# A change to a kernel

A Trainium2 kernel in raw Bass. Each change is traced through the code before it is run; then its result is given, and at the end why.

## The inputs

From the reference program:

~~~python
D_MODEL = 1024
BATCH = 1
SEQ = 1024
DEPTH = 1
CONV_DIM = D_MODEL
CONV_KERNEL = 31
POOL_DIM = D_MODEL
POOL_WINDOWS = (2, 4, 8, 16)
N_POOL_GROUPS = len(POOL_WINDOWS)
POOL_GROUP_DIM = POOL_DIM // N_POOL_GROUPS
POOL_OUT_GROUP_DIM = D_MODEL // N_POOL_GROUPS
D_FF = 2816
FFN_KERNEL = 3
IN_COLS = 2 * CONV_DIM + POOL_DIM + 2 * D_MODEL
EPS = 1e-6
kernel_name = "hybrid_gated_conformer_pool_block"
_drawn_inputs = setup_inputs
def setup_inputs(seed: int = 0) -> dict:
    key = jax.random.key(seed)
    ks = jax.random.split(key, 20)
    f32 = jnp.float32
    nrm = lambda k, shape: jax.random.normal(k, shape, f32)
    L, D = DEPTH, D_MODEL
    return {
        "x": nrm(ks[0], (BATCH, SEQ, D)),
        "w_in": nrm(ks[1], (L, D, IN_COLS)) * D ** -0.5,
        "b_in": nrm(ks[2], (L, IN_COLS)) * 0.02,
        "conv_dw_w": nrm(ks[3], (L, CONV_KERNEL, CONV_DIM)) * CONV_KERNEL ** -0.5,
        "conv_dw_b": nrm(ks[4], (L, CONV_DIM)) * 0.02,
        "conv_ln_g": 1.0 + 0.05 * nrm(ks[5], (L, CONV_DIM)),
        "conv_ln_b": 0.02 * nrm(ks[6], (L, CONV_DIM)),
        "conv_w_out": nrm(ks[7], (L, CONV_DIM, D)) * CONV_DIM ** -0.5,
        "pool_w": nrm(ks[8], (L, N_POOL_GROUPS, POOL_GROUP_DIM, POOL_OUT_GROUP_DIM)) * POOL_GROUP_DIM ** -0.5,
        "pool_scale": 1.0 + 0.05 * nrm(ks[9], (L, D)),
        "mix_w_out": nrm(ks[10], (L, D, D)) * D ** -0.5,
        "norm_mix": 1.0 + 0.05 * nrm(ks[11], (L, D)),
        "ffn_w_up": nrm(ks[12], (L, D, 2 * D_FF)) * D ** -0.5,
        "ffn_dw_w": nrm(ks[13], (L, FFN_KERNEL, 2 * D_FF)) * FFN_KERNEL ** -0.5,
        "ffn_dw_b": nrm(ks[14], (L, 2 * D_FF)) * 0.02,
        "ffn_w_down": nrm(ks[15], (L, D_FF, D)) * D_FF ** -0.5,
        "norm_ffn": 1.0 + 0.05 * nrm(ks[16], (L, D)),
        "norm_final": 1.0 + 0.05 * nrm(ks[17], (D,)),
    }
def setup_inputs(seed=0):
    import zlib
    import numpy as np
    out = dict(_drawn_inputs(seed))
    spreads = {}
    factors = {'b_in': 6.445,
     'conv_dw_b': 4.413,
     'conv_ln_g': 2.858,
     'conv_ln_b': 8.0,
     'ffn_dw_b': 4.066,
     'pool_scale': 3.492,
     'norm_ffn': 2.711}
    for name, (base, spread) in spreads.items():
        noise = np.random.default_rng([zlib.crc32(name.encode()), seed]).standard_normal(out[name].shape)
        drawn = base * np.exp(spread * noise) if base else spread * noise
        out[name] = __import__('jax').numpy.asarray(drawn.astype(out[name].dtype))
    for name, factor in factors.items():
        out[name] = (out[name] * factor).astype(out[name].dtype)
    return out
~~~

## The kernel

This version passes the check below. Parts that the changes do not touch are left out, as marked.

~~~python
EPS = 1e-6
P = 128
SEQ = 1024
HALF = SEQ // 2
PARTS = 4
PART = SEQ // PARTS
DM = 1024
KT = DM // P
TAPS = 31
PHASE = (TAPS + 1) // 2
PAD = PHASE - 1
WINDOWS = (2, 4, 8, 16)
NG = len(WINDOWS)
# ... lines 14 to 16 left out
CH = 8 * P
PLAIN = 2
BLOCK = 4 * HALF
# ... lines 20 to 29 left out
PAIR0 = 2
# ... lines 31 to 33 left out
CHUNK, TURN = {}, {}
# ... lines 35 to 39 left out
N_OUT = 5 * KT
# ... lines 41 to 44 left out
PRODUCTS = ("W11*B11", "S2*T2", "S1*T1", "S3*T3", "W12*B21", "W22*T4", "S4*B22")
NP7 = len(PRODUCTS)
P1, P6, P5, P7, P2, P4, P3 = range(NP7)
GP = KT - PAIR0
GATE_OPS = NP7 * GP
FIRST_GATE = CHUNK["a", PAIR0]
# ... lines 51 to 110 left out
def added_by(t):
    return sum(len(ADDED[q]) for q, _ in GROUPS[:t + 1])
# ... lines 113 to 115 left out
def sums_of(b):
    return sum({D6: 2, D5: 1, D7: 1}.get(q, 0) for q, _, _ in BLOCKS[:b + 1])
# ... lines 118 to 120 left out
LOADS = (
    "b0 b1 x0 u0 u1 even u2 u3 u4 u5 b2 b3 u6 u7 u8 u9 b4 u10 b5 b6 b7 x1 odd u11 u12 u13 u14 b8 u15 b9 u16 "
# ... lines 123 to 126 left out
BY_VECTOR = (
    "u8 u9 u10 a0 a1 u11 u12 u13 w8 u14 u15 w9 u16 u17 w10 a2 a3 w11 u18 u19 u20 u21 u22 u23 a4 w12 w13 a5 w14 "
    "a6 w15 a7 a8 w16 a9 a10 w17 w18 a11 w19 a12 w20 w21 w22 w23 a13 a14 u24 u25 u26 u27 u28 u29 w24 w25 w26 "
    "w27 w28 w29 w30 u30 u31 w31 u32 u33 w32 u34 u35 w33 w34 w35 a15 w36 w37 w38 a16 w39 w40 w41 a17 w42 u36 "
# ... lines 131 to 138 stand in the diff
    from contextlib import ExitStack
    f32, f32r = mybir.dt.float32, mybir.dt.float32r
    ACT = mybir.ActivationFunctionType
    ALU = mybir.AluOpType
# ... lines 143 to 148 left out
    with ctx:
# ... lines 150 to 157 left out
        def sems(*names):
            return [sem(n) for n in names]
        TS = KT * SEQ
        hi_f, h_hi = two_views("hi_f", "h_hi", TS)
        lo_f, h_lo = two_views("lo_f", "h_lo", TS)
        res, res_r = two_views("res", "res_r", TS)
        cv, cv_r = two_views("cv", "cv_r", TS)
        ga, ga_r = two_views("ga", "ga_r", TS)
        raw = sb("raw", 2 * CH)
        w_hi, w_lo = sb("w_hi", 2 * CH, f32r), sb("w_lo", 2 * CH, f32r)
        GLW = 2 * (PAD + HALF)
# ... lines 169 to 176 left out
        def slot(n, a=0, b=SEQ):
            return ps[:, n * SEQ + a:n * SEQ + b]
# ... lines 179 to 202 left out
        sq = [tmp[:, i * GLW:i * GLW + SEQ] for i in range(2)]
        def sq2(t):
            return sq[1][:, t % 2 * HALF:(t % 2 + 1) * HALF]
        def up_kept(t, s):
            return t[:, 6 * SEQ + s * CH:6 * SEQ + (s + 1) * CH]
        NORM2_AT = {KT + 1: (0, 1, 2), KT + 2: (3, 4), KT + 3: (5, 6), KT + 4: (7,)}
        raw_ffn = [tmp[:, 0:BLOCK], res[:, 0:BLOCK]]
        raw_down = [tmp[:, 0:BLOCK], tmp[:, BLOCK:2 * BLOCK], cv[:, 6 * SEQ:8 * SEQ], ga[:, 6 * SEQ:8 * SEQ], raw[:, 0:BLOCK]]
        w_sum = [tmp[:, 3 * SEQ + 64 + i * HALF:3 * SEQ + 64 + (i + 1) * HALF] for i in range(2)]
        acc_a = [raw[:, 0:SEQ], tile(res, 2), tile(res, 4)]
        acc_b = [raw[:, SEQ:2 * SEQ], tile(res, 3), tile(res, 5)]
        v1 = [res[:, 6 * SEQ + i * HALF:6 * SEQ + (i + 1) * HALF] for i in (1, 0)]
        u2, u3 = (res[:, 7 * SEQ + i * HALF:7 * SEQ + (i + 1) * HALF] for i in (1, 0))
        g_in = [tmp[:, (2 + i) * SEQ:(3 + i) * SEQ] for i in range(2)]
        def four(t, i, h=None):
# ... lines 218 to 226 stand in the diff
            return t[:, k * SEQ:(k + 2) * SEQ].rearrange("p (k n) -> p k n", k=2)[:, :, HALF:SEQ]
        def halves_of(t):
            return t.rearrange("p (k n) -> p k n", k=2)
        def gate_out(c, h):
            return tile(ga, c, *span(h)) if c == KT - 1 else second_half(hi_f, h)
# ... lines 232 to 237 left out
        gate_w = [raw[:, i * HALF:(i + 1) * HALF] for i in range(4)]
        def gate_op(w_t, n):
            return w_t[:, gate_slot(n) * HALF:(gate_slot(n) + 1) * HALF]
        def gate_bank(g, i):
            return bank(6 if (g, i) == (GP - 1, 2) else (0, 1, 7, 2, 3)[(3 * g + i) % 5])
# ... lines 243 to 251 stand in the diff
                return m_t[:, at:at + HALF]
            row, col = int(name[1]) - 1, int(name[2]) - 1
            return tile(h_t, 4 * row + k, *span(col))
# ... lines 255 to 258 left out
        U_HOME = ("B11", "T2", "T1", "T3", "B21", "B22")
        U_FREE = (P1, P6, P5, P7, P2, P3)
# ... lines 261 to 266 left out
        def u_tile(h_t, m_t, u):
            i, n = u % U_SLOTS, u_pieces(u)[1]
            name, k = U_HOME[i // 2], 2 * (i % 2)
            if name[0] == "T":
                at = (int(name[1]) - 1) * BLOCK + k * HALF
                return m_t[:, at:at + n * HALF].rearrange("p (k n) -> p k n", k=n)
            row, col = int(name[1]) - 1, int(name[2]) - 1
            at = (4 * row + k) * SEQ
# ... lines 275 to 287 left out
        def op_source(d):
            b, at = block_of(d)
# ... lines 290 to 292 left out
        POS_SUMS, POS_STD = 48, (0, 4, 8)
# ... lines 294 to 314 left out
        pw_hi = [ga_r[:, (4 + i) * SEQ:(4 + i) * SEQ + GW] for i in range(2)]
        pw_lo = [ga_r[:, (4 + i) * SEQ + GW:(4 + i) * SEQ + 2 * GW] for i in range(2)]
        gain_loaded, par_loaded, pw_loaded, out_stored = sems("gain_loaded", "par_loaded", "pw_loaded", "out_stored")
# ... lines 318 to 320 left out
        raw_loaded = [sem(f"raw_loaded{s}") for s in range(2)]
        split_go, w_hi_done, w_split, w_used = sems("split_go", "w_hi_done", "w_split", "w_used")
        consts, root_ready = sems("consts", "root_ready")
        inverted = sem("inverted")
        s1_half, s1_out, pool_mm = sems("s1_half", "s1_out", "pool_mm")
        var_done, std_done, bc_done = sems("var_done", "std_done", "bc_done")
        def norm(i, names):
            return {"nth": i + 1} | {n: sem(f"norm{i}_{n}") for n in names}
        n1 = [norm(p, ("val", "hi", "lo_v", "lo_p")) for p in range(NF)]
        pos_sum, third_half, val_half, first_glu = sems("pos_sum", "third_half", "val_half", "first_glu")
        pads, sums, pw_hi_done, pw_lo_done, p_mean, p_hi, p_lo = sems(
            "pads", "sums", "pw_hi_done", "pw_lo_done", "p_mean", "p_hi", "p_lo")
        gated = sem("gated")
        val_out, glu_done, conv_tap, conv_last, cv_done, cs_done, gb_done = sems(
# ... lines 335 to 341 stand in the diff
        n2 = [norm(NF + 1 + h, ("val", "hi", "lo_v", "lo_p")) for h in range(2)]
        x1_loaded = sem("x1_kept_most")
        x1_back = [sem(f"x1_back{i}") for i in range(MP)]
        x1_last = sem("x1_kept_last")
        t_sum, t_hi, t_lo = sems("t_sum", "t_hi", "t_lo")
        f_raw = [sem(f"f_raw{i}") for i in range(2)]
        f_sum, f_whi, f_wlo, f_used = sems("f_sum", "f_whi", "f_wlo", "f_used")
        f_v1, f_post = sems("f_v1", "f_post")
        f_acca, f_accb, f_ca1, f_ca, f_cb1, f_cb, f_gelu, f_g = sems(
# ... lines 351 to 355 left out
        g_t, g_hi, g_lo, d_sum, d_sum4, dn_ev = sems("g_t", "g_hi", "g_lo", "d_sum", "d_sum4", "dn_ev")
        half_sq, half_sum = sems("half_sq", "half_sum")
        x2_mm, x2_done, last_gain, last_scale, last_out = sems("x2_mm", "x2_done", "last_gain", "last_scale", "last_out")
        nf = [norm(NF + 3 + h, ("sq", "sum", "out")) for h in range(len(FINAL))]
        x1_kept = nc.dram_tensor("x1_kept", (KT * P, SEQ), f32, kind="Internal").ap()
        norm_dram, y_dram, a_dram = (nc.dram_tensor(n, (KT * P, w), f32, kind="Internal").ap().rearrange("(k p) n -> p k n", p=P)
# ... lines 362 to 364 left out
        def wait(eng, s, v):
            if not (isinstance(v, int) and v <= 0):
                eng.wait_ge(s, v)
# ... lines 368 to 370 left out
        def _(sp):
            x_s, x_d = res[:, :].rearrange("p (k n) -> p k n", k=KT), xT.rearrange("(k p) n -> p k n", p=P)
            x_p = x.rearrange("(k p) n -> p k n", p=P)
            def load_positions(k0, k1):
                sp.dma_start(x_pos[:, k0 * SEQ:k1 * SEQ].rearrange("p (k n) -> p k n", k=k1 - k0),
                             x_p[:, k0:k1, :]).then_inc(pos_loaded[k0], 16)
            def load_x(p, k0, k1):
                a, b = FIRST[p]
                sp.dma_start(x_s[:, k0:k1, a:b], x_d[:, k0:k1, a:b]).then_inc(x_loaded[p][k0], 16)
            def load_weights(n):
                s = n % 2
                sp.dma_start(raw[:, s * CH:(s + 1) * CH], wstream[n * P:(n + 1) * P, :]).then_inc(raw_loaded[s], 16)
# ... lines 383 to 400 left out
            def load_chunks(i0, i1):
                with sp.Fori(i0, i1) as i:
                    for s in range(2):
                        sp.wait_ge(w_split, 2 * i + s - 1)
                        sp.dma_start(raw[:, s * CH:(s + 1) * CH],
                                     wstream[bass.ds((2 * i + s) * P, P), :]).then_inc(raw_loaded[s], 16)
            def load_gates(g):
                for s in range(2):
                    if g == 0:
                        sp.wait_ge(w_split, FIRST_GATE - 1 + s)
                    elif s == 0:
                        sp.wait_ge(f_sum, 4 * g)
                        sp.wait_ge(f_wlo, NP7 * (g - 1) + P2 + 1)
                    else:
                        sp.wait_ge(f_wlo, NP7 * (g - 1) + P4 + 1)
                    load_weights(FIRST_GATE + 2 * g + s)
            def tiles(t, k0, k1):
                return t[:, k0 * SEQ:k1 * SEQ].rearrange("p (k n) -> p k n", k=k1 - k0)
            def keep_gate(c):
                sp.wait_ge(s1_out, gates_read(c - PAIR0, 4))
                sp.dma_start(halves_of(a_dram[:, c, :]), two_seconds(hi_f, 0)).then_inc(a_kept, 16)
            def keep_pooled(c):
# ... lines 423 to 468 stand in the diff
                sp.wait_ge(f_wlo, n)
                sp.dma_start(dst, wffn[b * P:(b + 1) * P, :]).then_inc(f_raw[b % 2], 16)
            g_d = g_dram.rearrange("(o i p) n -> p o i n", o=len(PIECES), p=P)
            def keep_even(i):
                sp.wait_ge(f_g, 2 * i + 1)
                wait(sp, e_kept[i % 2], 16 * (i // 2))
# ... lines 475 to 477 left out
            def keep_odd(i):
                sp.wait_ge(f_g, 2 * i + 2)
                wait(sp, o_kept[i % 2], 48 * (i // 2))
# ... lines 481 to 484 left out
            def load_u(u):
# ... lines 486 to 490 left out
                wait(sp, u_back[u % UNITS], 16 * (u // UNITS))
                sp.wait_ge(f_used, u_freed(u))
                sp.dma_start(u_raw(u), g_d[:, o, i:i + n, :]).then_inc(u_back[u % UNITS], 16)
            def load_block(b):
                q, m, c = BLOCKS[b]
                if b == 0:
                    sp.wait_ge(f_wlo, operand(FT - 1))
                elif b in (2, 3):
                    sp.wait_ge(f_used, operand(FT - 1, P4) + 1)
                else:
                    sp.wait_ge(f_wlo, FIRST_DOWN + ops_before_block(b))
# ... lines 502 to 510 left out
            def load_x1(m):
                if m == 0:
                    sp.wait_ge(f_wlo, FIRST_DOWN)
# ... lines 514 to 543 left out
            def store(f, k0, k1, done, n):
                a, b = FINAL[f]
                sp.wait_ge(done, n)
                sp.dma_start(o_d[:, k0:k1, a:b], x_s[:, k0:k1, a:b]).then_inc(out_stored, 16)
# ... lines 548 to 556 left out
        def _(pool):
# ... lines 558 to 564 left out
            def split(n, s, i):
                pool.wait_ge(raw_loaded[s], 16 * (i + 1))
                wait(pool, w_used, n - 3 if isinstance(n, int) and n < N_FIRST + 2 else n - 1)
                pool.sem_inc(split_go, 1)
                r, hi, lo = (t[:, s * CH:(s + 1) * CH] for t in (raw, w_hi, w_lo))
                pool.tensor_scalar(hi, r, 1.0, 0.0, ALU.mult, ALU.add).then_inc(w_hi_done, 1)
                pool.wait_ge(w_hi_done, n + 1)
                pool.tensor_tensor(lo, r, hi.bitcast(f32), ALU.subtract).then_inc(w_split, 1)
            def beside(what, i):
# ... lines 574 to 580 left out
                if what == "cs":
                    pool.wait_ge(cv_done, i + 1)
                    wait(pool, cs_done, i)
                    pool.tensor_tensor(csum, csum, tile(cv, i), ALU.add).then_inc(cs_done, 1)
                if what == "gb":
                    pool.wait_ge(s1_out, out_of(TURN["b", i]))
# ... lines 587 to 596 stand in the diff
                        pool.wait_ge(p_hi, 2 * i + j + 1)
                        pool.tensor_tensor(pp_lo[j], px[j][:, WPAD:], pp_hi[j].bitcast(f32), ALU.subtract).then_inc(p_lo, 1)
                if what == "w":
                    pool.wait_ge(pw_loaded, 16)
                    wait(pool, pool_mm, 2 * (i - 1))
# ... lines 602 to 605 left out
            def split_first(n):
                pool.wait_ge(raw_loaded[n % 2], 16 * (n // 2 + 1))
                r, (hi, lo) = raw[:, n % 2 * CH:(n % 2 + 1) * CH], first_w(n)
                pool.tensor_scalar(hi, r, 1.0, 0.0, ALU.mult, ALU.add).then_inc(w_hi_done, 1)
                pool.wait_ge(w_hi_done, n + 1)
                pool.tensor_tensor(lo, r, hi.bitcast(f32), ALU.subtract).then_inc(w_split, 1)
            def low_halves(z, a, b, bufs, ks=range(1, KT, 2)):
                for k in ks:
                    pool.wait_ge(z["hi"], k + 1)
# ... lines 615 to 620 left out
            for n in range(2, FIRST_GATE):
# ... lines 622 to 630 left out
            def gate_low(g, j, src):
                n = NP7 * g + j
                pool.wait_ge(f_whi, n + 1)
                pool.tensor_tensor(gate_op(w_lo, n), src, gate_op(w_hi, n).bitcast(f32), ALU.subtract).then_inc(f_wlo, 1)
# ... lines 635 to 648 stand in the diff
                gate_low(g, P5, s1)
                pool.wait_ge(f_sum, 4 * g + 3)
                gate_low(g, P7, w21)
                if g == 0:
                    beside("glu", KT - 1)
                gate_low(g, P2, w12)
                pool.wait_ge(f_wlo, NP7 * g + P5 + 1)
                pool.tensor_tensor(s1, s2, w12, ALU.add).then_inc(f_sum, 1)
                gate_low(g, P4, w22)
                pool.wait_ge(f_sum, 4 * g + 4)
                gate_low(g, P3, s1)
                if g == 1:
                    beside("cs", KT - 2)
            pool.sem_inc(w_split, 2 * GP)
            pool.sem_inc(w_hi_done, 2 * GP)
# ... lines 664 to 670 stand in the diff
            splits(N_OUT // 2 + 1, FIRST_LOW // 2)
            for n in range(FIRST_LOW, N_FFN):
                split(n, n % 2, n // 2)
                low_halves(n2[0], *span(0), None, (2 * (n - FIRST_LOW) + 1,))
            for n in range(N_FFN, N_FFN + 2):
                split(n, n % 2, n // 2)
            for n in range(N_FFN + 2, NCHUNKS):
                s = n % 2
                pool.wait_ge(raw_loaded[s], 16 * (n // 2 + 1))
                pool.wait_ge(w_used, N_FFN)
                hi, lo = up_kept(cv_r, s), up_kept(ga_r, s)
                pool.tensor_scalar(hi, raw[:, s * CH:(s + 1) * CH], 1.0, 0.0, ALU.mult, ALU.add).then_inc(w_hi_done, 1)
                pool.wait_ge(w_hi_done, n + 1)
                pool.tensor_tensor(lo, raw[:, s * CH:(s + 1) * CH], hi.bitcast(f32), ALU.subtract).then_inc(w_split, 1)
            low_halves(n2[1], *span(1), None)
            def w_low(n, src):
                pool.wait_ge(f_whi, n + 1)
                hi = ring_part(w_hi, h_hi, cv_r, ring_slot(n))
                lo = ring_part(w_lo, h_lo, ga_r, ring_slot(n))
                pool.tensor_tensor(lo, src, hi.bitcast(f32), ALU.subtract).then_inc(f_wlo, 1)
            def down_low(d):
                n, w = FIRST_DOWN + d, chunk_cols(OPS[d][2])
                pool.wait_ge(f_whi, n + 1)
                hi = ring_part(w_hi, h_hi, cv_r, ring_slot(n))[:, 0:w]
                lo = ring_part(w_lo, h_lo, ga_r, ring_slot(n))[:, 0:w]
                pool.tensor_tensor(lo, op_source(d), hi.bitcast(f32), ALU.subtract).then_inc(f_wlo, 1)
            def quarter(t, i):
                return t[:, i * HALF:(i + 1) * HALF]
            for p in range(PLAIN, FT):
                w, n, done = raw_ffn[p % 2], operand(p), 4 * (p - PLAIN + GP)
                w11, w12, w21, w22 = (quarter(w, i) for i in range(4))
# ... lines 702 to 705 left out
                else:
                    pool.wait_ge(f_wlo, n)
                pool.tensor_tensor(w_sum[0], w21, w22, ALU.add).then_inc(f_sum, 1)
                pool.wait_ge(f_sum, done + 1)
                if p == PLAIN:
                    pool.wait_ge(t_lo, 4 + 1)
                pool.tensor_tensor(w_sum[1], w_sum[0], w11, ALU.add).then_inc(f_sum, 1)
                if p == PLAIN:
                    pool.wait_ge(t_lo, 4 + 2)
                pool.tensor_tensor(w21, w11, w21, ALU.add).then_inc(f_sum, 1)
                w_low(n + P1, w11)
                pool.wait_ge(f_sum, done + 2)
                w_low(n + P6, w_sum[1])
                w_low(n + P5, w_sum[0])
                pool.wait_ge(f_sum, done + 3)
                w_low(n + P7, w21)
                w_low(n + P2, w12)
                pool.wait_ge(f_wlo, n + P2 + 1)
# ... lines 724 to 742 left out
        def _(act):
# ... lines 744 to 748 left out
            def square_sum(k):
                act.wait_ge(pos_loaded[k if k < 4 else k // 2 * 2], 16)
                x_k, at = x_pos[:, k * SEQ:(k + 1) * SEQ], POS_SUMS + k
# ... lines 752 to 759 left out
                act.activation(tile(h_hi, k, *FIRST[p]), n1_val(p, k), ACT.Copy).then_inc(n1[p]["hi"], 1)
# ... lines 761 to 780 left out
            def second_value(h):
                out = planes(tmp[:, GLW:2 * GLW])[:, :, PAD + h * PART:PAD + (h + 1) * PART]
                act.activation(out, apart(slot(3, *span(h))), ACT.Identity, bias=par1("b_in", 1)).then_inc(val_out if h else val_half, 1)
# ... lines 784 to 789 left out
            act.dma_start(norm_dram, res[:, :].rearrange("p (k n) -> p k n", k=KT)[:, :, HALF:SEQ]).then_inc(norm_kept, 16)
# ... lines 791 to 796 left out
            act.wait_ge(norm_kept, 16)
# ... lines 798 to 800 left out
            def read_out(turn, second, second_val, out_ap, func, **kw):
                for h in range(2):
                    act.wait_ge(*((s1_half, turn + 1) if h == 0 else (second, second_val)))
                    act.activation(out_ap[:, h * HALF:(h + 1) * HALF], slot(1, *span(h)), func, **kw).then_inc(s1_out, 1)
            def value(c, n):
                act.wait_ge(w_used, n + 1)
                wait(act, cv_done, c - 1)
                act.activation(glu_planes(c), apart(slot(0)), ACT.Identity, bias=par1("b_in", c)).then_inc(val_out, 1)
            def gate(c, turn, n):
                if c == 6:
                    act.wait_ge(p_lo, 2 * NG)
                for h in range(2):
                    act.wait_ge(*((s1_half, turn + 1) if h == 0 else (w_used, n + 1)))
                    act.activation(planes(tile(cv, c))[:, :, h * PART:(h + 1) * PART], apart(slot(1, *span(h))),
                                   ACT.Sigmoid, bias=par1("b_in", KT + c)).then_inc(s1_out, 1)
            def gate_a(c, turn, n):
                read_out(turn, w_used, n + 1, tile(ga, c), ACT.Sigmoid, bias=par1("b_in", 3 * KT + c))
            def gate_b(c, turn, n):
                wait(act, gb_done, c)
                if isinstance(c, int) and c == 0:
                    act.wait_ge(p_mean, 2 * NG)
                read_out(turn, w_used, n + 1, sgb, ACT.Sigmoid, bias=par1("b_in", 4 * KT + c))
            def pool_in(t, turn, n):
                wait(act, p_lo, 2 * (t // 2))
                read_out(turn, w_used, n + 1, px[t % 2][:, WPAD:], ACT.Identity, bias=par1("b_in", 2 * KT + t))
            def pool_hi(g):
                for j in range(2):
                    act.wait_ge(p_mean, 2 * g + j + 1)
                    wait(act, pool_mm, 2 * g)
                    act.activation(pp_hi[j], px[j][:, WPAD:], ACT.Copy).then_inc(p_hi, 1)
            def pool_out(g, turn):
                for m in range(2):
# ... lines 833 to 845 stand in the diff
                    act.wait_ge(raw_loaded[0], 16 * (FIRST_GATE // 2 + g + 1))
                s1, s2 = gate_sums(g)
                src, sums = ((gate_w[0], 0), (s2, 2), (s1, 1), (gate_w[2], 3), (gate_w[1], 0), (gate_w[3], 0), (s1, 4))[j]
                if sums:
                    act.wait_ge(f_sum, 4 * g + sums)
                if n < 4:
                    act.wait_ge(w_used, FIRST_GATE - 1 + n // 2)
                else:
                    act.wait_ge(f_used, gate_slot_free(n))
                act.activation(gate_op(w_hi, n), src, ACT.Copy).then_inc(f_whi, 1)
            handlers = {"g": gate, "a": gate_a, "b": gate_b, "p": pool_in}
            hi_after = {("p", 1): 0, ("m", 0): 1, ("m", 1): 2, ("m", 2): 3}
            for kind, i in START[3:]:
                if kind == "m":
                    pool_out(i, TURN[kind, i])
                elif kind == "v":
                    value(i, CHUNK[kind, i])
                else:
# ... lines 864 to 873 stand in the diff
                    gate_high(0, P6)
            def gate_first(g):
                act.wait_ge(f_used, NP7 * g + P1 + 1)
                if g >= 2:
                    act.wait_ge(f_post, gate_posted(g - 2, "c21"))
                act.activation(gate_v1[g % 2], gate_bank(g, 0), ACT.Copy).then_inc(f_v1, 1)
            def gate_a1(g):
                c = PAIR0 + g
                act.wait_ge(f_used, NP7 * g + P2 + 1)
                if PAIR0 < c < KT - 1:
                    act.wait_ge(a_kept, gates_kept(c - 1)[0])
                act.activation(gate_out(c, 0), gate_bank(g, 0), ACT.Sigmoid, bias=par1("b_in", 3 * KT + c)).then_inc(s1_out, 1)
            def gate_b_half(g, h):
                act.wait_ge(f_post, gate_posted(g, "c22" if h else "c21"))
                act.activation(sgb_half[h], sgb_half[h], ACT.Sigmoid, bias=par1("b_in", 4 * KT + PAIR0 + g)).then_inc(s1_out, 1)
            def gate_a2(g):
                act.wait_ge(f_post, gate_posted(g, "c12"))
                half = gate_out(PAIR0 + g, 1)
                act.activation(half, half, ACT.Sigmoid, bias=par1("b_in", 3 * KT + PAIR0 + g)).then_inc(s1_out, 1)
            def ln_squares(*cs):
                for c in cs:
                    act.wait_ge(ln["d"], c + 1)
                    wait(act, ln["sum"], c - 1)
                    act.activation(sq[c % 2], tile(cv, c), ACT.Square).then_inc(ln["sq"], 1)
            def ln_silu(*cs):
                for c in cs:
                    act.wait_ge(ln["n"], c + 1)
                    act.activation(tile(cv, c), tile(cv, c), ACT.Silu, bias=par1("ln_b", c), scale=par1("ln_g", c)).then_inc(ln["z"], 1)
            def z_high(h, *cs):
                for c in cs:
                    act.wait_ge(ln["z"], c + 1)
                    if h and c == 0:
                        act.wait_ge(a_kept, gates_kept(KT - 2)[0])
                        act.wait_ge(y_kept, gates_kept(KT - 2)[1])
                    used = (P1, P2, P2, P3)[2 * h + c // (KT // 2)]
                    act.wait_ge(f_used, GATE_OPS - NP7 + used + 1)
                    act.activation(tile(h_hi, c, *span(h)), together(tile(cv, c))[:, h * PART:(h + 1) * PART, :],
                                   ACT.Copy).then_inc(z_hi, 1)
# ... lines 912 to 997 left out
                act.activation(tile(h_hi, k, *span(h)), tile(res, k, *span(h)), ACT.Copy).then_inc(n2[h]["hi"], 1)
# ... lines 999 to 1008 left out
            def t_high(name, n_sum, src):
# ... lines 1010 to 1012 left out
                at = int(name[1]) - 1
# ... lines 1014 to 1043 left out
            def pair_high(p, j):
                w, done = raw_ffn[p % 2], 4 * (p - PLAIN + GP)
                if j == P1:
                    act.wait_ge(f_raw[p % 2], 16 * ((p - PLAIN) // 2 + 1))
                at, sums = {P1: (0, 0), P6: (None, 2), P5: (None, 1), P7: (2, 3), P2: (1, 0), P4: (3, 0), P3: (1, 4)}[j]
# ... lines 1049 to 1145 left out
                act.activation(nf_sq[j % 2] if j else nf_total[:, HALF:SEQ], tile(res, k, HALF, SEQ), ACT.Square).then_inc(nf[0]["sq"], 1)
# ... lines 1147 to 1160 left out
                act.activation(nf_sq[t % 2][:, 0:PART], tile(res, LAST_TILES[t % 2], *FINAL[f]), ACT.Square).then_inc(nf[f]["sq"], 1)
# ... lines 1162 to 1188 left out
        def _(dve):
# ... lines 1190 to 1246 left out
            def conv(c, between={}):
                base = c * (3 * PHASE - 1)
                if isinstance(c, int) and c == 0:
                    dve.wait_ge(first_glu, 5)
                else:
                    dve.wait_ge(glu_done, 2 * c)
                wait(dve, cv_done, c)
                acc_b, acc_e, acc_o = bank(4), bank(5), bank(6)
                n = 0
                for u in range(PHASE):
                    if u in between:
                        between[u]()
                    back = PHASE - 1 - u
                    sums = [(acc_b, glu_both(c, back), both_w[:, bass.ds(c * PHASE + u, 1)]),
                            (acc_e, glu(c, 0, back), par1("conv_w", c * TAPS + 2 * u))]
                    if back:
                        sums.append((acc_o, glu(c, 1, back - 1), par1("conv_w", c * TAPS + 2 * u + 1)))
                    for acc, x, w in sums:
                        if u == 0:
                            dve.tensor_scalar(acc, x, w, None, ALU.mult).then_inc(conv_tap, 1)
                        else:
                            dve.wait_ge(conv_tap, base + n - 2)
                            out = x if acc is acc_o and back == 1 else acc
                            dve.scalar_tensor_tensor(out=out, in0=x, scalar=w, in1=acc, op0=ALU.mult,
                                                     op1=ALU.add).then_inc(conv_tap, 1)
                        n += 1
                even, odd = (cv[:, bass.ds(c * SEQ + i * HALF, HALF)] for i in range(2))
                bias = par1("conv_b", c)
                dve.wait_ge(conv_tap, base + n)
                dve.tensor_tensor(odd, acc_b, glu(c, 1), ALU.subtract).then_inc(conv_last, 1)
                dve.scalar_tensor_tensor(out=even, in0=glu(c, 1, 1), scalar=bias, in1=acc_e, op0=ALU.add,
                                         op1=ALU.add).then_inc(conv_last, 1)
                dve.wait_ge(conv_last, 2 * c + 2)
                dve.scalar_tensor_tensor(out=odd, in0=odd, scalar=bias, in1=acc_e, op0=ALU.add,
                                         op1=ALU.subtract).then_inc(cv_done, 1)
# ... lines 1282 to 1299 left out
            conv(0)
            dve.wait_ge(norm_kept, 16)
            conv(1, {4: lambda: pool_mean(0)})
            for c in range(2, 5):
                pool_mean(c - 1)
                conv(c)
            conv(5)
# ... lines 1307 to 1313 stand in the diff
                dve.wait_ge(f_v1, g + 1)
                dve.wait_ge(f_used, NP7 * g + P6 + 1)
                if PAIR0 < c < KT - 1:
                    dve.wait_ge(a_kept, gates_kept(c - 1)[0])
                dve.tensor_tensor(gate_out(c, 1), gate_v1[g % 2], gate_bank(g, 1), ALU.subtract).then_inc(f_post, 1)
            def gate_c22(g):
                dve.wait_ge(f_used, NP7 * g + P7 + 1)
                dve.wait_ge(gb_done, PAIR0 + g)
                if g == 0:
                    dve.wait_ge(f_sum, 4)
# ... lines 1324 to 1326 left out
            def gate_c21(g):
                dve.wait_ge(f_used, NP7 * g + P4 + 1)
                if g == 0:
                    dve.wait_ge(f_wlo, NP7)
                dve.tensor_tensor(sgb_half[0], gate_bank(g, 1), gate_v1[g % 2], ALU.subtract).then_inc(f_post, 1)
            def gate_c12(g):
                dve.wait_ge(f_used, NP7 * g + P3 + 1)
                dve.wait_ge(f_post, gate_posted(g, "u2"))
                half = gate_out(PAIR0 + g, 1)
                dve.tensor_tensor(half, half, gate_bank(g, 2), ALU.add).then_inc(f_post, 1)
            def gate_pooled(g):
                c = PAIR0 + g
                dve.wait_ge(y_kept, pooled_back(c))
                dve.wait_ge(s1_out, gates_read(g, 2 if g == GP - 2 else 3))
# ... lines 1341 to 1361 stand in the diff
            gate_c21(2)
            dve.wait_ge(cs_done, KT - 1)
            dve.wait_ge(cv_done, KT)
            dve.tensor_tensor(csum, csum, tile(cv, KT - 1), ALU.add).then_inc(cs_done, 1)
            last_of(2)
            dve.wait_ge(ln["mean"], 2)
            def centre(*cs):
                for c in cs:
                    dve.tensor_tensor(tile(cv, c), tile(cv, c), slot(2), ALU.subtract).then_inc(ln["d"], 1)
            def add_square(*ks):
                for k in ks:
                    dve.wait_ge(ln["sq"], k + 1)
                    wait(dve, ln["sum"], k)
                    if k == 0:
                        dve.tensor_copy(csum, sq[0]).then_inc(ln["sum"], 1)
                    else:
                        dve.tensor_tensor(csum, csum, sq[k % 2], ALU.add).then_inc(ln["sum"], 1)
            centre(0, 1, 2)
            gate_u2(3)
# ... lines 1381 to 1398 left out
            def ln_scaled(*cs):
                for c in cs:
                    if c == 0:
                        dve.wait_ge(bc_done, ln["nth"])
                    dve.tensor_tensor(tile(cv, c), tile(cv, c), slot(2), ALU.mult).then_inc(ln["n"], 1)
            def z_low(h, *cs):
                for c in cs:
                    dve.wait_ge(z_hi, KT * h + c + 1)
                    if h and c == 0:
                        dve.wait_ge(f_wlo, GATE_OPS)
                    if h and c == 2:
                        dve.wait_ge(f_post, gate_posted(GP - 1, "c21"))
# ... lines 1411 to 1416 left out
            gate_u2(5)
# ... lines 1418 to 1420 left out
            z_low(0, 0, 1, 2)
            gate_c21(5)
            z_low(0, 3, 4, 5, 6, 7)
# ... lines 1424 to 1430 stand in the diff
                for j in range(2):
                    m = 2 * i + j
                    dve.wait_ge(w_used, N_OUT + m + 1)
                    dve.tensor_tensor(slot(j), slot(j), tile(ga, m), ALU.mult).then_inc(co_a, 1)
                    dve.wait_ge(co_a, m + 1)
                    dve.tensor_tensor(tile(res, m), slot(j), tile(res, m), ALU.add).then_inc(co_m, 1)
                    dve.wait_ge(co_hi, m + 1)
                    dve.tensor_tensor(tile(ga_r, m), tile(res, m), tile(cv_r, m).bitcast(f32), ALU.subtract).then_inc(co_lo, 1)
# ... lines 1439 to 1453 left out
            def norm2(h, k):
# ... lines 1455 to 1460 left out
                if k % 2:
                    dve.wait_ge(z["hi"], k)
# ... lines 1463 to 1489 left out
            def t_low(name, n, src):
                dve.wait_ge(t_hi, 4 + n)
                at = 2 * (int(name[1]) - 1)
# ... lines 1493 to 1578 left out
            def weight_sum(b):
                dve.wait_ge(d_raw[block_place(b)[0]], 16 * block_count(b))
                if BLOCKS[b][0] == D6:
                    w11, w12, w21, w22 = (quarter_of(b, i) for i in range(4))
# ... lines 1583 to 1623 left out
                dve.tensor_tensor(total, total, nf_sq[j][:, 0:PART], ALU.add).then_inc(nf[f]["sum"], 1)
# ... lines 1625 to 1665 left out
        def _(pe):
# ... lines 1667 to 1713 left out
            def broadcast(z, dst, std):
                n = dst.shape[-1] // P
                pe.wait_ge(inverted, z["nth"])
                for j in range(n):
                    col = small[:, std + n + j:std + n + j + 1]
                    last = nc.tensor.matmul(dst[:, j * P:(j + 1) * P], col.to_broadcast([P, P]), ident[:, :], start=True, stop=True)
                last.then_inc(bc_done, 1)
# ... lines 1721 to 1730 left out
            def first(n, k, dst, a, b):
                hi, lo = first_w(n)
# ... lines 1733 to 1778 left out
            def through_slot1(kind_n, s, turn):
                pe.wait_ge(w_split, kind_n + 1)
                for h in range(2):
                    wait(pe, s1_out, 2 * turn + h - 1)
# ... lines 1783 to 1790 left out
            def pool_map(g, turn):
                pe.wait_ge(pw_lo_done, g + 1)
                pe.wait_ge(p_lo, 2 * (g + 1))
                for m in range(2):
                    for h in range(2):
                        pe.wait_ge(s1_out, 2 * (turn + m) + h - 1)
                        for k in range(2):
                            c = (2 * k + m) * P
                            last = three(slot(1, *span(h)), pw_hi[g % 2][:, c:c + P], pw_lo[g % 2][:, c:c + P],
# ... lines 1800 to 1802 left out
            for kind, i in START[N_FIRST:]:
                if kind == "m":
                    pool_map(i, TURN[kind, i])
                elif kind == "v":
                    value(i, CHUNK[kind, i], CHUNK[kind, i] % 2)
                else:
# ... lines 1809 to 1816 stand in the diff
                n = NP7 * g + j
                pe.wait_ge(f_wlo, n + 1)
                hi, lo = gate_op(w_hi, n), gate_op(w_lo, n)
                for k in range(4):
                    mm = three(gate_bank(g, i), hi[:, k * P:(k + 1) * P], lo[:, k * P:(k + 1) * P],
                               *gate_moving(PRODUCTS[j].partition("*")[2], k), first and k == 0, k == 3, not first)
                mm.then_inc(f_used, 1)
            for g in range(GP):
                if g == 0:
                    pe.wait_ge(val_out, KT - 1)
                elif g == 1:
                    pe.wait_ge(s1_out, out_of(TURN[LAST_PLAIN]))
                else:
# ... lines 1830 to 1854 stand in the diff
                gate_product(g, P4, 1, False)
                pe.wait_ge(f_post, gate_posted(g, "c22"))
                gate_product(g, P3, 2, False)
                if g == 2:
                    for h in range(2):
                        mean_of(slot(2, *span(h)), csum[:, h * HALF:(h + 1) * HALF], (cs_done, KT), ln["mean"])
            pe.sem_inc(w_used, 2 * GP)
            pe.wait_ge(f_post, gate_posted(GP - 1, "c21"))
# ... lines 1863 to 2067 left out
~~~

## The check

Each version is built for the chip and then run in the instruction-level simulator with its race detector on. The run must end, and the outputs must be finite and agree with the reference within bounds. A version can fail by a data race, a semaphore race, a deadlock, NaN or inf, wrong values, a read of memory that it has not written, or a refusal by the build. The simulator fills memory that was never written with NaN and refuses most reads of bytes that still belong to an earlier tile. The race detector takes semaphore waits and drains, with what follows from them, as order. Queue order serves between TensorE's matmuls and transposes, except in the row-tile case below; on another engine it does not order a compute instruction's write after an earlier compute instruction's read, whatever the distance. It also counts as data races, when nothing orders them, two engines on one PSUM bank and 32-partition quadrant, reads included; two matmuls from different row tiles of one tiling mode into one bank and quadrant; and two Pool instructions in which different Q7 cores both read or both write the same 16 partitions, the cores being counted from each operand's start partition. A wait on an engine's compute instruction covers its earlier compute instructions. Most reads of SBUF or PSUM bytes last written under another tensor's name are refused, padding included.

## Change 1, to the kernel above

~~~diff
--- before.py
+++ after.py
@@ -131,8 +131,8 @@
     "u37 w43 u38 u39 a18 u40 u41 a19"
 ).split()
 BESIDE = {4: ["w0", "w1"], 5: ["glu1"], 8: ["lo0", "cs0"], 9: ["glu2"], 12: ["lo1", "cs1", "w2"],
-          13: ["glu3"], 16: ["lo2", "cs2", "w3"], 17: ["glu4"], 20: ["cs3"], 21: ["lo3"], 22: ["glu5", "gb0"],
-          23: ["gb1"], 25: ["glu6", "cs4", "b0"], 26: ["b1", "cs5"]}
+          13: ["glu3"], 16: ["lo2", "cs2", "w3"], 17: ["glu4"], 20: ["cs3", "b0"], 21: ["lo3"], 22: ["glu5", "gb0"],
+          23: ["gb1"], 25: ["glu6", "cs4"], 26: ["b1", "cs5"]}
 def build(nc, x, xT, wstream, wffn, pool_w, params, outT):
     import concourse.bass as bass
     from concourse import mybir
@@ -218,9 +218,12 @@
             if h is None:
                 return t[:, i * SEQ:i * SEQ + BLOCK].rearrange("p (k n) -> p k n", k=4)
             return t[:, i * SEQ:(i + 4) * SEQ].rearrange("p (k n) -> p k n", k=4)[:, :, h * HALF:(h + 1) * HALF]
-        T_AT = {"T4": 0, "T1": 2, "T3": 4, "T2": 6}
+        T_HI = {"T4": 0, "T1": 2, "T3": 4, "T2": 6}
+        T_LO = {"T2": 0, "T1": 2, "T3": 4, "T4": 6}
+        def t_hi_place(name):
+            return four(ga_r, T_HI[name])
         def t_place(t, name):
-            return four(t, T_AT[name])
+            return four(t, T_LO[name])
         def second_half(t, k):
             return tile(t, k, HALF, SEQ)
         def two_seconds(t, k):
@@ -243,9 +246,9 @@
         def gates_read(g, n):
             return out_of(TURN[LAST_PLAIN]) + 4 * g + n
         def gates_kept(c):
-            return 16 * c, 16 * (NG + 2 * (c - 1) + (c == KT - 2))
+            return 16 * c, 16 * (NG + 2 * (c - 1))
         def pooled_back(c):
-            return gates_kept(KT - 2)[1] if c == KT - 1 else 16 * (NG + 2 * (c - 1) - 1)
+            return 16 * (NG + 2 * (c - 1) - 1)
         def moving(h_t, m_t, name, k):
             if name[0] == "T":
                 at = (int(name[1]) - 1) * BLOCK + k * HALF
@@ -335,7 +338,7 @@
             "val_out", "glu_done", "conv_tap", "conv_last", "cv_done", "cs_done", "gb_done")
         ln = norm(NF, ("mean", "d", "sq", "sum", "n", "z"))
         z_hi, z_lo = sems("z_hi", "z_lo")
-        norm_kept, y_kept, a_kept = sems("norm_kept", "y_kept", "a_kept")
+        norm_kept, y_kept, a_kept, t_back = sems("norm_kept", "y_kept", "a_kept", "t_back")
         co_a, co_m, co_hi, co_lo = sems("co_a", "co_m", "co_hi", "co_lo")
         x1_done = sem("x1_done")
         n2_sq, n2_sum = sems("n2_sq", "n2_sum")
@@ -423,46 +426,55 @@
                 sp.wait_ge(gb_done, c + 1)
                 sp.dma_start(halves_of(y_dram[:, c, :]), pooled(c)).then_inc(y_kept, 16)
             def load_pooled(c):
-                sp.wait_ge(y_kept, pooled_back(c - 1) if c == KT - 1 else gates_kept(c - 1)[1])
+                sp.wait_ge(y_kept, gates_kept(c - 1)[1])
                 if c == PAIR0:
                     sp.wait_ge(w_used, FIRST_GATE)
                 elif c == KT - 1:
-                    sp.wait_ge(f_used, NP7 * (GP - 1) + P6 + 1)
+                    sp.wait_ge(f_used, NP7 * (GP - 1) + P4 + 1)
                 sp.dma_start(pooled(c), halves_of(y_dram[:, c, :])).then_inc(y_kept, 16)
             load_chunks(2, FIRST_GATE // 2 - 1)
             sp.wait_ge(w_split, FIRST_GATE - 3)
             load_weights(FIRST_GATE - 2)
             sp.wait_ge(gb_done, PAIR0)
+            sp.wait_ge(y_kept, 16 * 2)
             sp.dma_start(y_dram[:, 0:2, :], tiles(res, 0, 2)).then_inc(y_kept, 16)
+            sp.wait_ge(y_kept, 16 * 3)
+            for name, k in (("T3", 0), ("T2", 4)):
+                sp.dma_start(t_place(res, name), norm_dram[:, k:k + 4, :]).then_inc(norm_kept, 16)
             sp.wait_ge(w_split, FIRST_GATE - 2)
             load_weights(FIRST_GATE - 1)
-            sp.wait_ge(y_kept, 16 * NG)
-            for name, k in (("T3", 0), ("T2", 4)):
-                sp.dma_start(t_place(res, name), norm_dram[:, k:k + 4, :]).then_inc(norm_kept, 16)
             sp.wait_ge(s1_out, out_of(TURN["a", 1]))
             sp.dma_start(a_dram[:, 0:2, :], tiles(ga, 0, 2)).then_inc(a_kept, 16)
             load_gates(0)
             load_pooled(PAIR0)
-            for c in range(PAIR0, KT - 1):
+            for c in range(PAIR0, KT - 2):
                 load_gates(c - PAIR0 + 1)
-                if c == KT - 2:
-                    load_pooled(c + 1)
                 keep_gate(c)
                 keep_pooled(c)
-                if c < KT - 2:
-                    load_pooled(c + 1)
-            sp.wait_ge(f_sum, 4 * GP)
-            sp.wait_ge(f_wlo, GATE_OPS - NP7 + P2 + 1)
-            load_weights(N_OUT)
-            sp.wait_ge(f_wlo, GATE_OPS - NP7 + P4 + 1)
-            load_weights(N_OUT + 1)
-            for k0, k1, j in ((6, 7, P6), (2, 4, P5), (4, 6, P7), (0, 2, P4)):
-                sp.wait_ge(f_used, GATE_OPS - NP7 + j + 1)
-                if k0 == 6:
-                    sp.wait_ge(a_kept, gates_kept(k0)[0])
-                    sp.wait_ge(y_kept, gates_kept(k0)[1])
-                sp.dma_start(tiles(ga, k0, k1), a_dram[:, k0:k1, :]).then_inc(a_kept, 16)
-                sp.dma_start(tiles(res, k0, k1), y_dram[:, k0:k1, :]).then_inc(a_kept, 16)
+                load_pooled(c + 1)
+            load_gates(GP - 1)
+            sp.wait_ge(ln["sum"], KT)
+            for s in range(2):
+                sp.dma_start(sq[s], wstream[(N_OUT + s) * P:(N_OUT + s + 1) * P, :]).then_inc(raw_loaded[s], 16)
+            def gates_back(k0, k1, done):
+                sp.wait_ge(*done)
+                sp.dma_start(tiles(ga, k0, k1), a_dram[:, k0:k1, :]).then_inc(norm_kept, 16)
+            def pooled_again(k0, k1, done):
+                sp.wait_ge(*done)
+                sp.dma_start(tiles(res, k0, k1), y_dram[:, k0:k1, :]).then_inc(norm_kept, 16)
+            def last_used(j):
+                return f_used, GATE_OPS - NP7 + j + 1
+            pooled_again(0, 2, last_used(P6))
+            gates_back(2, 4, last_used(P5))
+            pooled_again(2, 4, last_used(P5))
+            gates_back(4, 6, last_used(P7))
+            pooled_again(4, 6, last_used(P7))
+            keep_gate(KT - 2)
+            keep_pooled(KT - 2)
+            load_pooled(KT - 1)
+            gates_back(0, 2, last_used(P4))
+            gates_back(KT - 2, KT - 1, (a_kept, gates_kept(KT - 2)[0]))
+            pooled_again(KT - 2, KT - 1, (y_kept, gates_kept(KT - 2)[1]))
             load_chunks(N_OUT // 2 + 1, NCHUNKS // 2)
             o_d = outT.rearrange("(k p) n -> p k n", p=P)
             def ffn_weights(b, dst, n):
@@ -587,10 +599,9 @@
                     pool.tensor_tensor(tile(res, i), sgb, tile(res, i), ALU.mult).then_inc(gb_done, 1)
                 if what == "b":
                     name, k = (("T1", 0), ("T4", 4))[i]
-                    pool.wait_ge(norm_kept, 48)
-                    pool.wait_ge(y_kept, 16 * NG)
+                    pool.wait_ge(y_kept, 16 * NG if i else 16)
                     pool.tensor_tensor(t_place(res, name), four(h_hi, k, 0).bitcast(f32), four(h_lo, k, 0).bitcast(f32),
-                                       ALU.add).then_inc(norm_kept, 1)
+                                       ALU.add).then_inc(t_back, 1)
                 if what == "lo":
                     wait(pool, pool_mm, 2 * i)
                     for j in range(2):
@@ -635,14 +646,15 @@
             for g in range(GP):
                 w11, w12, w21, w22 = gate_w
                 s1, s2 = gate_sums(g)
-                gate_low(g, P1, w11)
-                pool.wait_ge(raw_loaded[1], 16 * (FIRST_GATE // 2 + g + 1))
+                for s in range(2):
+                    pool.wait_ge(raw_loaded[s], 16 * (FIRST_GATE // 2 + g + 1))
                 wait(pool, f_wlo, NP7 * g)
                 if g == 0:
                     pool.wait_ge(gb_done, PAIR0)
                 pool.tensor_tensor(s1, w21, w22, ALU.add).then_inc(f_sum, 1)
                 pool.wait_ge(f_sum, 4 * g + 1)
                 pool.tensor_tensor(s2, s1, w11, ALU.add).then_inc(f_sum, 1)
+                gate_low(g, P1, w11)
                 pool.wait_ge(f_sum, 4 * g + 2)
                 gate_low(g, P6, s2)
                 pool.tensor_tensor(w21, w11, w21, ALU.add).then_inc(f_sum, 1)
@@ -664,7 +676,7 @@
             for s, j in ((0, P2), (1, P3)):
                 pool.wait_ge(raw_loaded[s], 16 * (N_OUT // 2 + 1))
                 pool.wait_ge(f_used, GATE_OPS - NP7 + j + 1)
-                r, hi, lo = (t[:, s * CH:(s + 1) * CH] for t in (raw, w_hi, w_lo))
+                r, (hi, lo) = sq[s], (t[:, s * CH:(s + 1) * CH] for t in (w_hi, w_lo))
                 pool.tensor_scalar(hi, r, 1.0, 0.0, ALU.mult, ALU.add).then_inc(w_hi_done, 1)
                 pool.wait_ge(w_hi_done, N_OUT + s + 1)
                 pool.tensor_tensor(lo, r, hi.bitcast(f32), ALU.subtract).then_inc(w_split, 1)
@@ -833,13 +845,14 @@
                     read_out(turn + m, pool_mm, 2 * g + m + 1, tile(res, 2 * g + m), ACT.Copy, scale=par1("scale", 2 * g + m))
                 if g:
                     act.wait_ge(s1_out, out_of(turn + 1))
+                    wait(act, y_kept, (0, 0, 16, 16 * 3)[g])
                     act.dma_start(y_dram[:, 2 * g:2 * g + 2, :], res[:, 2 * g * SEQ:2 * (g + 1) * SEQ].rearrange(
                         "p (k n) -> p k n", k=2)).then_inc(y_kept, 16)
             def gate_t(name, n):
                 act.wait_ge(t_sum, n)
                 if name == "T4":
                     act.wait_ge(a_kept, 16)
-                act.activation(t_place(ga_r, name), t_place(res, name), ACT.Copy).then_inc(t_hi, 1)
+                act.activation(t_hi_place(name), t_place(res, name), ACT.Copy).then_inc(t_hi, 1)
             def gate_high(g, j):
                 n = NP7 * g + j
                 if j == P1:
@@ -864,10 +877,11 @@
                     handlers[kind](i, TURN[kind, i], CHUNK[kind, i])
                 if (kind, i) in hi_after:
                     pool_hi(hi_after[kind, i])
-                if (kind, i) == ("a", 1):
-                    gate_t("T2", 3)
+                if (kind, i) == ("a", 0):
                     gate_t("T1", 3)
                     gate_t("T3", 3)
+                    gate_t("T2", 3)
+                if (kind, i) == ("a", 1):
                     gate_t("T4", 4)
                 if (kind, i) == ("v", KT - 1):
                     gate_high(0, P1)
@@ -1307,7 +1321,7 @@
             def gate_t_low(name, n):
                 dve.wait_ge(t_hi, n)
                 dve.wait_ge(t_sum, 4)
-                dve.tensor_tensor(t_place(res_r, name), t_place(res, name), t_place(ga_r, name).bitcast(f32),
+                dve.tensor_tensor(t_place(res_r, name), t_place(res, name), t_hi_place(name).bitcast(f32),
                                   ALU.subtract).then_inc(t_lo, 1)
             def gate_u2(g):
                 c = PAIR0 + g
@@ -1341,21 +1355,22 @@
                 dve.tensor_tensor(pooled(c), halves_of(sgb), pooled(c), ALU.mult).then_inc(gb_done, 1)
             t1, t2, t3, t4 = (t_place(res, name) for name in ("T1", "T2", "T3", "T4"))
             def gate_t_sums():
-                dve.wait_ge(norm_kept, 48 + 1)
+                dve.wait_ge(norm_kept, 48)
+                dve.wait_ge(t_back, 1)
                 dve.tensor_tensor(t1, t1, t3, ALU.subtract).then_inc(t_sum, 1)
                 dve.wait_ge(t_sum, 1)
                 dve.tensor_tensor(t3, t3, t2, ALU.subtract).then_inc(t_sum, 1)
                 dve.wait_ge(t_sum, 2)
                 dve.tensor_tensor(t2, t1, t2, ALU.add).then_inc(t_sum, 1)
             def gate_t4():
-                dve.wait_ge(norm_kept, 48 + 2)
+                dve.wait_ge(t_back, 2)
                 dve.wait_ge(t_sum, 3)
                 dve.tensor_tensor(t4, t4, t2, ALU.subtract).then_inc(t_sum, 1)
             def last_of(g):
                 gate_c12(g)
                 gate_pooled(g)
-            conv(6, {5: gate_t_sums, 6: gate_t4, 8: lambda: gate_t_low("T2", 1), 9: lambda: gate_t_low("T1", 2),
-                     10: lambda: gate_t_low("T3", 3), 11: lambda: gate_t_low("T4", 4), 15: lambda: gate_u2(0)})
+            conv(6, {0: gate_t_sums, 3: lambda: gate_t_low("T1", 1), 4: lambda: gate_t_low("T3", 2), 5: gate_t4,
+                     6: lambda: gate_t_low("T2", 3), 9: lambda: gate_t_low("T4", 4), 14: lambda: gate_u2(0)})
             conv(7, {1: lambda: gate_c22(0), 3: lambda: gate_c21(0), 4: lambda: last_of(0), 6: lambda: gate_u2(1),
                      8: lambda: gate_c22(1), 10: lambda: gate_c21(1), 11: lambda: last_of(1), 13: lambda: gate_u2(2),
                      15: lambda: gate_c22(2)})
@@ -1424,7 +1439,7 @@
             gate_c12(5)
             z_low(1, 0, 1, 2, 3, 4, 5, 6, 7)
             gate_pooled(5)
-            dve.wait_ge(a_kept, gates_kept(KT - 2)[0] + 16 * 8)
+            dve.wait_ge(norm_kept, 48 + 16 * 8)
             dve.wait_ge(s1_out, gates_read(GP - 1, 4))
             dve.wait_ge(gb_done, KT)
             with dve.Fori(0, KT // 2) as i:
@@ -1809,8 +1824,8 @@
                     through_slot1(CHUNK[kind, i], CHUNK[kind, i] % 2, TURN[kind, i])
             def gate_moving(name, k):
                 if name[0] == "T":
-                    at = T_AT[name] * SEQ + k * HALF
-                    return ga_r[:, at:at + HALF], res_r[:, at:at + HALF]
+                    hi, lo = T_HI[name] * SEQ + k * HALF, T_LO[name] * SEQ + k * HALF
+                    return ga_r[:, hi:hi + HALF], res_r[:, lo:lo + HALF]
                 row, col = int(name[1]) - 1, int(name[2]) - 1
                 return tile(h_hi, 4 * row + k, *span(col)), tile(h_lo, 4 * row + k, *span(col))
             def gate_product(g, j, i, first):
@@ -1830,25 +1845,25 @@
                     pe.wait_ge(f_post, gate_posted(g - 2, "c21"))
                 gate_product(g, P1, 0, True)
                 if g == 0:
-                    pe.wait_ge(t_lo, 1)
+                    pe.wait_ge(t_lo, 3)
                 elif g >= 2:
                     pe.wait_ge(f_post, gate_posted(g - 2, "c12"))
                 gate_product(g, P6, 1, True)
                 if g == 0:
-                    pe.wait_ge(t_lo, 2)
+                    pe.wait_ge(t_lo, 1)
                 elif g < GP - 1:
                     pe.wait_ge(s1_out, gates_read(g - 1, 1))
                 gate_product(g, P5, 2, True)
                 if g == 4:
                     variance(slot(3), [((ln["sum"], KT), csum)], var_done, KT)
                 if g == 0:
-                    pe.wait_ge(t_lo, 3)
+                    pe.wait_ge(t_lo, 2)
+                if g == 4:
+                    broadcast(ln, slot(2), 16)
                 pe.wait_ge(f_post, gate_posted(g, "u2"))
                 gate_product(g, P7, 1, False)
                 pe.wait_ge(f_v1, g + 1)
                 gate_product(g, P2, 0, False)
-                if g == 4:
-                    broadcast(ln, slot(2), 16)
                 if g == 0:
                     pe.wait_ge(t_lo, 4)
                 pe.wait_ge(f_post, gate_posted(g, "u3"))
~~~

### Trace

1. The hunks, in order.
- `BESIDE`: Pool's "b0" moves from step 25 to step 20.
- `T_AT` splits into `T_HI` (`ga_r` tiles 0/2/4/6 for T4/T1/T3/T2) and `T_LO` (`res` tiles 0/2/4/6 for T2/T1/T3/T4).
- `gates_kept`, `pooled_back`: the y_kept special cases go. New semaphore `t_back`.
- SP: T3/T2 loads move up behind y_kept 32 and 48. The gate loop ends at KT-3. Chunks N_OUT and N_OUT+1 load into `sq[s]` after `ln["sum"]` KT. Returned tiles count on `norm_kept`.
- Pool: "b" waits on y_kept 16 or 64 and counts on `t_back`. `gate_low(g, P1)` moves behind the first two sums. The N_OUT splits read `sq[s]`.
- ACT: waits before the y_dram stores; `gate_t` order and place.
- DVE: T sums and lows reordered; final wait on norm_kept 48+128.
- PE: t_lo values and `gate_moving` offsets; `broadcast` moves before P7.

2. Does the T placement agree everywhere? `BLOCK` is two tiles. ACT writes high parts at `t_hi_place`, DVE subtracts the same place into `t_place(res_r, name)`, and PE reads `T_HI` from `ga_r` and `T_LO` from `res_r`. Lows are made in the order T1, T3, T2, T4. PE waits 3 for P6 (S2*T2), 1 for P5 (T1), 2 for P7 (T3), 4 for P4 (T4). P6 already covers the smaller values. Consistent.

3. Are `res` tiles free when the T blocks arrive? Group 1 (tiles 2,3) is stored at y_kept 16, and b0 writes T1 there after 16. Group 2 (4,5) is stored after 16, reaching 32. SP waits 32, stores tiles 0,1 (48), waits 48, then loads T3 into 4,5 and T2 into 0,1. Group 3 waits 48 and reaches 64; b1 waits 64 and writes T4 into 6,7. Each increment starts after the previous total, so 16, 32, 48 and 64 each have one meaning. Could ACT's new wait for 48 close a cycle? It needs `gb_done` 2, hence `read_out` of b0 and b1 on ACT; whether m3 stands behind b1 in START is in lines left out. No fault can be rested on that.

4. y_kept afterwards: load 2 gives 80, equal to `pooled_back(2)` = 16*(4+2-1). Keep 2 gives 96, equal to `gates_kept(2)[1]`. At the end, load 6 gives 208, keep 6 gives 224 = `gates_kept(6)[1]`, load 7 gives 240 = `pooled_back(7)`. Agrees. `a_kept` now stops at 96 = `gates_kept(6)[0]`.

5. norm_kept: 16 from ACT, 32 from T3/T2, total 48; then eight returns: pooled 0-2, gates 2-4, pooled 2-4, gates 4-6, pooled 4-6, gates 0-2, gates 6, pooled 6. 48+128 agrees with `dve.wait_ge(norm_kept, 48 + 16 * 8)`. The returns follow the last reader: T2 low (P6), T1 (P5), T3 (P7), T4 high in ga 0,1 (P4). `load_pooled(KT - 1)` waits P4, and pooled 6 comes after it, so T4's low in 6,7 is finished with.

6. Pool's reorder: does s1 overwrite an s1 still read? `wait(pool, f_wlo, NP7 * g)` covers P3's low of the previous group, which itself waited for `f_whi` of P3, so ACT's read is done. P1's low now follows s2, but ACT's P1 high has no `f_sum` wait, so no cycle. For g=0, `gb_done` PAIR0 remains. The address from `gate_sums` is in lines left out.

7. The N_OUT load into `sq`. Shape: `sq[s]` is SEQ = 1024 columns, and CH = 1024. Readers of the squares are finished at `ln["sum"]` = 8, so the bytes are free of the squares. The semaphore is the other matter. The lines are
`sp.wait_ge(ln["sum"], KT)` and
`sp.dma_start(sq[s], ...).then_inc(raw_loaded[s], 16)`,
directly after `load_gates(GP - 1)`, which also ends in `load_weights(...)` on `raw_loaded[s]`.
The removed lines waited `f_sum` 4*GP = 24 and `f_wlo` 35+5 = 40 and 41 first, which implied that group 5's weights had landed and been consumed.

8. Numbers. N_OUT = 40, and the gate groups use 2*6 = 12 chunks, so FIRST_GATE = 28. Group 5 loads chunks 38 and 39, bringing each `raw_loaded[s]` to 16*20 = 320. ACT waits `raw_loaded[0]` 320 in `gate_high(5, P1)`; Pool waits 320 on both. Chunks 40 and 41 bring each to 336; Pool waits 336 = 16*(20+1) for those.

9. Can the chunk 40/41 increments occur before 320 has been waited for? That depends on whether `ln["sum"]` = 8 follows group 5's landing. PE says the reverse: `if g == 4: variance(slot(3), [((ln["sum"], KT), csum)], ...)` stands between P5 and P7 of group 4. So every square sum must be complete before PE issues P7 of group 4 (op 31).

10. Could ACT still have passed its 320 wait before the squares? `w_hi` has 2*CH = 2048 columns, four slots of 512. Ops 31 to 35 are five operands in four slots, so by the time op 35 (P1 of group 5) is written, some high write among 32..35 has waited for an op of at least 31 to be used, hence for the variance. A square queued behind `gate_high(5, P1)` on ACT would therefore hang the kernel. The squares precede it, and nothing on ACT makes `ln["sum"]` depend on its 320 wait.

11. Does another chain help? Pool's waits at 320 feed f_sum 21 onward and f_wlo 36 onward. The printed DVE lines from `centre` to `add_square` wait on `ln["mean"]`, `ln["sq"]`, `ln["sum"]`, none of which these feed; lines 1381 to 1398 are left out, but f_wlo 36 needs f_whi 36, which step 10 puts after the variance. SP issues group 5 after f_wlo 33 and 34 and itself waits on no `raw_loaded`.

12. So SP may issue chunk 38 and then chunk 40 on `raw_loaded[0]` with `ln["sum"]` already 8, and likewise 39 and 41 on `raw_loaded[1]`. Does the shared SP queue order completions? The Trainium skill's DMA page states completion is not FIFO per issuing engine, and that two DMAs in flight sharing one semaphore let a wait pass before the earlier has landed. From 304, sixteen increments of either DMA, or a mixture, reach 320. The wait at 320 has two possible sources. If met early, ACT and Pool would read `raw` while group 5's weights are still arriving: a data race as consequence, through the same unsound wait.

13. Remaining places, briefly. `broadcast` into `slot(2)` moved before P7; it waits `inverted`, and the bank neighbours depend on lines left out. `load_chunks(N_OUT // 2 + 1, ...)` starts at chunk 42 and waits w_split 41, so that load into `raw` follows N_OUT's split and is ordered.

14. Weighing: placements and the y_kept, a_kept, norm_kept and t_back counts agree. The unproved order is `raw_loaded[s]`, where two loads are in flight on one counter while a wait needs the intermediate value 320. It does not hang and the values may even come right, but the detector should report the wait as one that different increments can meet. Forecast: a semaphore race.

Verdict before the run: it fails with a semaphore race (chance of passing: 14 in 100).

### Result

The version deadlocked.

~~~text
DeadlockException: Deadlock detected!
simulate(): machine quiescent with 10 timeline(s) still parked — deadlock:
  Core 0: DVE waits for an instruction of its own.
  The program has branches, so an instruction said to be still to come may never run.
  Core 0: DVE is stuck at I-4430 (TensorTensor, kernel.py:1324): t_sum (Sem195) is 3 and must be >= 4. DVE I-4448 (TensorTensor, kernel.py:1368) would add 1, but comes 10 instructions after this wait, on the same engine; 4 more instructions would add to it.
  Core 0: ACT is stuck at I-2184 (EventSemaphore, just before kernel.py:855): t_sum (Sem195) is 3 and must be >= 4. DVE I-4448 (TensorTensor, kernel.py:1368) would add 1, but comes 10 instructions after I-4430, where DVE is stuck; 4 more instructions would add to it.
  Core 0: PL is stuck at I-963 (TensorTensor, kernel.py:645): f_whi (Sem201) is 0 and must be >= 1. ACT I-2191 (Activation, kernel.py:868) would add 1, but comes 5 instructions after I-2184, where ACT is stuck; 265 more instructions would add to it.
  Core 0: PE is stuck at I-7586 (EventSemaphore, just before kernel.py:1683): val_out (Sem155) is 6 and must be >= 7. ACT I-2188 (Activation, kernel.py:820) would add 1, but comes 3 instructions after I
~~~

## Trying a fix

DVE stands at line 1324 in gate_t_low with t_sum 3, needing 4; its own gate_t4, line 1368, comes ten instructions later. The changed conv(6) runs T1 and T3 lows at steps 3 and 4, gate_t4 at 5, but gate_t_low still waits 4 for every name. ACT (gate_t T4), Pool and PE follow; the message is cut in PE's line. The sums that read T1 and T3 before their lows overwrite them end at 3; only T2 is read by the fourth. So n 1 and 2 need 3, n 3 and 4 need 4, and the new order stays. Separately, trace steps 7 to 12 hold: chunks 40 and 41 count on raw_loaded beside 38 and 39. SP must wait for 320 first, which orders the later increments after those that the readers count.

~~~diff
--- before.py
+++ after.py
@@ -456,4 +456,5 @@
             sp.wait_ge(ln["sum"], KT)
             for s in range(2):
+                sp.wait_ge(raw_loaded[s], 16 * (N_OUT // 2))
                 sp.dma_start(sq[s], wstream[(N_OUT + s) * P:(N_OUT + s + 1) * P, :]).then_inc(raw_loaded[s], 16)
             def gates_back(k0, k1, done):
@@ -1321,5 +1322,5 @@
             def gate_t_low(name, n):
                 dve.wait_ge(t_hi, n)
-                dve.wait_ge(t_sum, 4)
+                dve.wait_ge(t_sum, 3 if n < 3 else 4)
                 dve.tensor_tensor(t_place(res_r, name), t_place(res, name), t_hi_place(name).bitcast(f32),
                                   ALU.subtract).then_inc(t_lo, 1)
~~~

T1 and T3 lows now pass at t_sum 3, so gate_t4 is reached and supplies 4 before the T2 low overwrites its input. ACT, Pool and PE can go on. The SP wait of 320 needs only two loads already issued, so it adds no cycle. The risk is a fault after the old stopping point: the returns into ga and res, the loads into sq, or the earlier broadcast, all of which touch lines left out. Chance of passing: 62 in 100.

The patched version passed the check.

The run confirms that the kernel ends with right values and no reported race; the patched version was not run on a chip. The patch cures the deadlock and keeps the new order. "only T2 is read by the fourth" is false: `t4, t4, t2` reads T4 too. No run tested the `raw_loaded[s]` hunk alone, and that it is needed rests on step 11, for which lines 1381 to 1398 are left out. It gives up loading chunk 40 beside 38, and 41 beside 38 or 39; its "must" is too strong, since a semaphore of their own would serve.

## Why change 1 failed

The rule comes from the code and the message: an engine cannot pass a wait that only its own later instruction meets.

In the kernel before the change the wait was harmless, because `gate_t4` stood at 6 and the first low at 8.

A chip would hang too: the Trainium skill's TensorE page calls the VectorE queue strict FIFO.

The trace in hindsight. Step 2 went wrong. It set out the low order T1, T3, T2, T4, matched it only to PE's `t_lo` values and closed with "Consistent". It assumed that each low's own waits could be met. The context line `dve.wait_ge(t_sum, 4)` in `gate_t_low`, beside `3: lambda: gate_t_low("T1", 1)` and `5: gate_t4`, shows the cycle before any run. Step 1 noted "T sums and lows reordered", and no step ran the DVE list.

Step 14's "It does not hang" is therefore false.

The `raw_loaded[s]` counts of step 8 recount correctly. No run tested that argument: the deadlock comes first in the failing version, and the patched version waits for 320 on each `raw_loaded[s]` before it issues the next load that counts on it.

To carry over. When a change reorders callbacks on one engine, replay that engine's list with each semaphore's value and check every wait inside the moved helpers, unchanged lines included, against the increments already issued.
